# A change to a kernel

A Trainium2 kernel in raw Bass for eight cores. Each change is traced through the code before it is run; then its result is given, and at the end why.

## The inputs

From the reference program:

~~~python
D_MODEL = 1024
BATCH = 16
SEQ = 2048
DEPTH = 2
N_MIXERS = 2
EPS = 1e-6
LRU_WIDTH = 1280
LRU_BLOCKS = 10
LRU_BLOCK_W = LRU_WIDTH // LRU_BLOCKS
LRU_CONV = 4
LRU_C = 8.0
N_HEADS = 16
HEAD_DIM = 64
N_KV = 4
GROUP = N_HEADS // N_KV
N_BRANCH = 3
CMP_BLOCK = 32
CMP_STRIDE = 16
CMP_HIDDEN = 256
SEL_BLOCK = 64
N_SELECT = 8
WINDOW = 512
Q_BLOCK = 64
FORCED_BONUS = 1e4
NEG = -1e30
Q_COLS = N_HEADS * HEAD_DIM
KV_COLS = 2 * N_KV * HEAD_DIM
NSA_IN = Q_COLS + N_BRANCH * KV_COLS + N_BRANCH * N_HEADS
D_FF = 3072
FFN_CONV = 3
def setup_inputs(seed: int = 0) -> dict:
    key = jax.random.key(seed)
    ks = iter(jax.random.split(key, 32))
    n_a = len(range(0, DEPTH, N_MIXERS))
    n_b = len(range(1, DEPTH, N_MIXERS))
    def nrm(shape, scale):
        return jax.random.normal(next(ks), shape, jnp.float32) * scale
    def gain(shape):
        return 1.0 + nrm(shape, 0.05)
    x = nrm((BATCH, SEQ, D_MODEL), 1.0)
    lru_norm_g = gain((n_a, D_MODEL))
    lru_w_in = nrm((n_a, D_MODEL, 2 * LRU_WIDTH), D_MODEL ** -0.5)
    lru_conv_w = nrm((n_a, LRU_CONV, LRU_WIDTH), LRU_CONV ** -0.5)
    lru_conv_b = nrm((n_a, LRU_WIDTH), 0.02)
    lru_gate_w = nrm((n_a, 2, LRU_BLOCKS, LRU_BLOCK_W, LRU_BLOCK_W), LRU_BLOCK_W ** -0.5)
    lru_gate_b = nrm((n_a, 2, LRU_WIDTH), 0.1)
    a_c = jax.random.uniform(next(ks), (n_a, LRU_WIDTH), jnp.float32, 0.9, 0.999)
    s = a_c ** (1.0 / LRU_C)
    lru_a_param = jnp.log(s) - jnp.log1p(-s)
    lru_w_out = nrm((n_a, LRU_WIDTH, D_MODEL), LRU_WIDTH ** -0.5)
    nsa_norm_g = gain((n_b, D_MODEL))
    nsa_w_in = nrm((n_b, D_MODEL, NSA_IN), D_MODEL ** -0.5)
    nsa_cmp_pos = nrm((n_b, 2, CMP_BLOCK, HEAD_DIM), 0.1)
    nsa_cmp_w1 = nrm((n_b, 2, CMP_BLOCK * HEAD_DIM, CMP_HIDDEN), (CMP_BLOCK * HEAD_DIM) ** -0.5)
    nsa_cmp_b1 = nrm((n_b, 2, CMP_HIDDEN), 0.02)
    nsa_cmp_w2 = nrm((n_b, 2, CMP_HIDDEN, HEAD_DIM), CMP_HIDDEN ** -0.5)
    nsa_w_out = nrm((n_b, Q_COLS, D_MODEL), Q_COLS ** -0.5)
    ffn_norm_g = gain((DEPTH, D_MODEL))
    ffn_w_in = nrm((DEPTH, D_MODEL, 2 * D_FF), D_MODEL ** -0.5)
    ffn_conv_w = nrm((DEPTH, FFN_CONV, D_FF), FFN_CONV ** -0.5)
    ffn_conv_b = nrm((DEPTH, D_FF), 0.02)
    ffn_w_out = nrm((DEPTH, D_FF, D_MODEL), D_FF ** -0.5)
    final_norm_g = gain((D_MODEL,))
    return {"x": x, "lru_norm_g": lru_norm_g, "lru_w_in": lru_w_in, "lru_conv_w": lru_conv_w,
            "lru_conv_b": lru_conv_b, "lru_gate_w": lru_gate_w, "lru_gate_b": lru_gate_b,
            "lru_a_param": lru_a_param, "lru_w_out": lru_w_out, "nsa_norm_g": nsa_norm_g,
            "nsa_w_in": nsa_w_in, "nsa_cmp_pos": nsa_cmp_pos, "nsa_cmp_w1": nsa_cmp_w1,
            "nsa_cmp_b1": nsa_cmp_b1, "nsa_cmp_w2": nsa_cmp_w2, "nsa_w_out": nsa_w_out,
            "ffn_norm_g": ffn_norm_g, "ffn_w_in": ffn_w_in, "ffn_conv_w": ffn_conv_w,
            "ffn_conv_b": ffn_conv_b, "ffn_w_out": ffn_w_out, "final_norm_g": final_norm_g}
~~~

## The kernel

This version passes the check below. Parts that the changes do not touch are left out, as marked.

~~~python
import contextlib
import numpy as np
import concourse.bass as bass
import concourse.mybir as mybir
from concourse.bass_utils import run_bass_kernel_spmd
F32 = mybir.dt.float32
BF16 = mybir.dt.bfloat16
AF = mybir.ActivationFunctionType
ALU = mybir.AluOpType
D = 1024
KC = 8
NT = 2048
TT = 512
NTT = 4
HT = 1024
LW = 1280
LN = 10
DFF = 3072
FJ = 24
EPS = 1e-6
SLOPES = [2.0 ** (-8.0 * (h + 1) / 16.0) for h in range(16)]
def tsl(tt):
    return slice(tt * TT, (tt + 1) * TT)
class Queue:
    def __init__(self, e):
        self.e = e
        self.met = {}
    def wait_ge(self, sem, v):
        if v > self.met.get(sem.name, 0):
            self.e.wait_ge(sem, v)
            self.met[sem.name] = v
class K:
    pass
def declare(K, nseq):
    nc = K.nc
    def din(name, shape, dt=F32):
        return nc.dram_tensor(name, list(shape), dt, kind="ExternalInput").ap()
    K.xT = din("xT", [nseq, 128, KC, NT])
    K.gains = din("gains", [128, 5, KC])
    K.lru_win = din("lru_win", [LN, 128, KC, 256])
    K.lru_gw = din("lru_gw", [LN, 128, 2, 128])
    K.lru_wout = din("lru_wout", [LN, 128, D])
    K.lru_vec = din("lru_vec", [128, LN, 8])
    K.ffn_win = din("ffn_win", [2, FJ, 128, KC, 256])
    K.ffn_wout = din("ffn_wout", [2, FJ, 128, D])
    K.ffn_vec = din("ffn_vec", [128, 2, FJ, 4])
    K.nsa_wch = din("nsa_wch", [24, 128, KC, 128])
    K.nsa_wtok = din("nsa_wtok", [128, KC, 560])
    K.nsa_w1 = din("nsa_w1", [2, 128, 16, 256])
    K.nsa_posP = din("nsa_posP", [128, 2, 16])
    K.nsa_b1T = din("nsa_b1T", [128, 4])
    K.nsa_w2k = din("nsa_w2k", [128, 2, 64])
    K.nsa_w2v = din("nsa_w2v", [128, 2, 64])
    K.c_qrow = din("c_qrow", [9, 16, NT])
    K.c_krow = din("c_krow", [64, NT])
    K.c_kcrow = din("c_kcrow", [9, 128])
    K.c_maskD = din("c_maskD", [128, 128])
    K.c_maskE = din("c_maskE", [128, 128])
    K.c_maskC = din("c_maskC", [128, NT])
    K.c_negI = din("c_negI", [128, 128])
    K.c_keep = din("c_keep", [128, 16, 32])
    K.c_addc = din("c_addc", [128, 16, 32])
    K.c_ident = din("c_ident", [128, 128])
    K.c_ovl = din("c_ovl", [128, 33])
    K.outT = nc.dram_tensor("outT", [nseq, 128, KC, NT], F32, kind="ExternalOutput").ap()
def allocate(K, top):
    nc = K.nc
    def on(stack):
        return lambda name, shape, dt=F32: stack.enter_context(nc.sbuf_tensor(name, list(shape), dt))
    sb = on(top)
    K.hT = sb("hT", [128, KC, NT])
    K.xn = sb("xn", [128, KC, NT], BF16)
    K.ones = sb("ones", [128, 128], BF16)
    K.gn = sb("gn", [128, 5, KC])
    K.lvec = sb("lvec", [128, LN, 8])
    K.lca = sb("lca", [128, LN, 2])
    K.fvec = sb("fvec", [128, 2, FJ, 4])
    K.lgb = sb("lgb", [128, LN, 2])
    K.epsc = sb("epsc", [128, 1])
    K.quarter = sb("quarter", [128, 1])
    K.carry = sb("carry", [128, 1])
    K.lc = [sb("lc%d" % i, [128, LN]) for i in range(6)]
    K.pair = [top.enter_context(nc.psum_tensor("pp%d" % i, [128, 2 * TT], F32))[:] for i in range(4)]
    K.psum = [K.pair[i // 2][:, (i % 2) * TT:(i % 2 + 1) * TT] for i in range(8)]
    K.xo = K.xn[:].rearrange("p k t -> p (k t)").bitcast(F32).rearrange("p (b k t) -> p b k t", b=2, k=KC)
    K.norm_buffers = {}
    def for_norms(flat, *stages):
        sq = [flat[:, i * 1024:(i + 1) * 1024].rearrange("p (k t) -> p k t", k=2) for i in range(2)]
        rs = [flat[:, (2 + i) * 1024:(3 + i) * 1024].bitcast(F32) for i in range(2)]
        for gi in stages:
            K.norm_buffers[gi] = sq, rs
    with contextlib.ExitStack() as ph:
        sb = on(ph)
        K.l_win = [sb("l_win%d" % i, [128, KC, 256], BF16) for i in range(2)]
        K.l_gw = [sb("l_gw%d" % i, [128, 2, 128], BF16) for i in range(2)]
        K.l_wo = [sb("l_wo%d" % i, [128, D], BF16) for i in range(5)]
        hy = sb("l_hy", [128, 8, NT], BF16)
        K.l_hy = [hy[:, i] for i in range(8)]
        for_norms(hy[:, 3:5].rearrange("p b t -> p (b t)"), 0, 1)
        K.l_y = [sb("l_y%d" % i, [128, HT]) for i in range(3)]
        K.l_xc = [sb("l_xc%d" % i, [128, HT]) for i in range(4)]
        K.l_xcb = [sb("l_xcb%d" % i, [128, HT], BF16) for i in range(2)]
        K.l_r = [sb("l_r%d" % i, [128, HT]) for i in range(2)]
        K.l_ig = [sb("l_ig%d" % i, [128, HT]) for i in range(2)]
        K.l_m = [sb("l_m%d" % i, [128, HT]) for i in range(2)]
    with contextlib.ExitStack() as ph:
        sb = on(ph)
        K.f_win = [sb("f_win%d" % i, [128, KC, 256], BF16) for i in range(2)]
        K.f_wo = [sb("f_wo%d" % i, [128, D], BF16) for i in range(8)]
        K.f_act = [sb("f_act%d" % i, [128, NT], BF16) for i in range(8)]
        K.f_apad = [sb("f_apad%d" % i, [128, 2 + NT]) for i in range(2)]
        K.f_ac = [sb("f_ac%d" % i, [128, HT]) for i in range(3)]
# ... lines 113 to 115 left out
        sb = on(ph)
        K.wch = [sb("n_wch%d" % i, [128, KC, 128], BF16) for i in range(3)]
        K.keep = sb("n_keep", [128, 16, 32], BF16)
        K.addc = sb("n_addc", [128, 16, 32], BF16)
        K.KA = sb("n_KA", [128, 2, 4, NT], BF16)
        for_norms(K.KA[:].rearrange("p a b c -> p (a b c)")[:, 10240:14336], 3)
        K.KCT = sb("n_KCT", [128, 4, 128], BF16)
        K.VCa = sb("n_VCa", [128, 4, 97], BF16)
        K.Vaug = sb("n_Vaug", [128, 2, 16, 4, 65], BF16)
        K.gts = sb("n_gts", [128, 16, 48])
        K.QA = sb("n_QA", [128, 3, 4, TT], BF16)
        K.ident = sb("n_ident", [128, 128], BF16)
        K.negI = sb("n_negI", [128, 128], BF16)
        K.maskD = sb("n_maskD", [128, 128], BF16)
        K.maskE = sb("n_maskE", [128, 128], BF16)
# ... lines 131 to 141 left out
        sb = on(ph)
        K.maskC = sb("n_maskC", [128, NT], BF16)
        K.pT = [sb("n_pT%d" % i, [128, 2 * TT], BF16) for i in range(3)]
        K.otok = [sb("n_otok%d" % i, [128, 4, 256]) for i in range(2)]
        K.otokb = [sb("n_otokb%d" % i, [128, 4, 256], BF16) for i in range(2)]
        K.otmp = [sb("n_otmp%d" % i, [128, 4, 64]) for i in range(2)]
        K.rden = [sb("n_rden%d" % i, [128, 4, 1]) for i in range(2)]
        K.ff = [sb("n_ff%d" % i, [128, 4, 1]) for i in range(2)]
        K.imp = sb("n_imp", [128, 4, 32])
        K.itmp = [sb("n_itmp%d" % i, [128, 4, 32]) for i in range(2)]
        K.top8 = sb("n_top", [128, 4, 8])
        K.selbp = sb("n_selbp", [128, 4, 128], BF16)
        sb("n_gap", [128, 24])
        K.wtok = sb("n_wtok", [128, KC, 560], BF16)
        K.oTq = K.wtok[:].rearrange("p k c -> p (k c)")[:, 0:KC * TT].rearrange("p (k t) -> p k t", t=TT)
def semaphores(K, stack):
    def sem(name):
        return stack.enter_context(K.nc.semaphore(name))
    def sems(name, n):
        return [sem("%s%d" % (name, i)) for i in range(n)]
    K.d_const = sem("d_const")
    K.d_x, K.d_out = sems("d_x", 4), sems("d_out", 4)
    K.d_lwin, K.d_lgw, K.d_lwo = sems("d_lwin", 2), sems("d_lgw", 2), sems("d_lwo", 5)
    K.d_fwin, K.d_fwo = sems("d_fwin", 2), sems("d_fwo", 8)
    K.d_wch, K.d_qrow = sems("d_wch", 3), sems("d_qrow", 3)
    K.d_nw1, K.d_nw2, K.d_nb1, K.d_krow = sem("d_nw_a"), sem("d_nw_b"), sem("d_nb"), sem("d_krow")
    K.d_wtok, K.d_ntab, K.d_nkeep = sem("d_wtok"), sem("d_ntab"), sem("d_nkeep")
    K.setup, K.lcstep, K.act_lc = sem("setup"), sem("lcstep"), sem("act_lc")
    K.sq_done, K.ss_done, K.ln_done, K.rs_done, K.xn_done = sem("sq_done"), sem("ss_done"), sem("ln_done"), sem("rs_done"), sem("xn_done")
    K.l_tile = sem("l_tile")
    K.l_tap, K.l_cast, K.l_gelu, K.l_tanh = sem("l_tap"), sem("l_cast"), sem("l_gelu"), sem("l_tanh")
    K.l_asq, K.l_a, K.l_mult = sem("l_asq"), sem("l_a"), sem("l_mult")
    K.l_carry, K.l_conv, K.l_ix, K.l_ixm = sem("l_carry"), sem("l_conv"), sem("l_ix"), sem("l_ixm")
    K.l_scan, K.l_hy_done, K.l_resid = sem("l_scan"), sem("l_hy_done"), sem("l_resid")
    K.f_tile, K.f_eva, K.f_tap, K.f_gelu = sem("f_tile"), sem("f_eva"), sem("f_tap"), sem("f_gelu")
    K.f_padz, K.f_conv, K.f_act_done, K.f_resid = sem("f_padz"), sem("f_conv"), sem("f_act_done"), sem("f_resid")
    K.n_p, K.p_act, K.p_dve, K.n_set = sem("n_p"), sem("p_act"), sem("p_dve"), sem("n_set")
    K.c_score, K.c_exp, K.c_pv, K.sum_free = sem("c_score"), sem("c_exp"), sem("c_pv"), sem("sum_free")
    K.n_fill, K.fill_act, K.fill_dve = sem("n_fill"), sem("fill_act"), sem("fill_dve")
    K.sel_done, K.o_done, K.v_step = sem("sel_done"), sem("o_done"), sem("v_step")
    K.selz, K.n_pzero = sem("selz"), sem("n_pzero")
def norm_tile(s, gi, tt):
    return (5 * s + gi) * NTT + tt
def after_norm(K, s, gi, tt=NTT - 1):
    return (norm_tile(s, gi, tt) + 1) * KC
def before_norm(K, s, gi, tt):
    if gi == 0:
        return K.d_x[tt], 16 * (s + 1)
    if gi == 1:
        return K.l_resid, 32 * s + 16 + 4 * (tt + 1)
    if gi == 3:
        return K.fill_dve, s * N_FD + FILL_OF["w", tt, 7].dves
    return K.f_resid, 96 * (2 * s + gi // 4) + 80 + 4 * (tt + 1)
def norm_bank(K, gi, tt):
    return K.psum[(4 if gi == 3 else 6) + tt % 2]
def norm_scalar(K, act, s, gi, tt):
    n = norm_tile(s, gi, tt)
    sq, rs = K.norm_buffers[gi]
    to = rs[tt % len(rs)]
    act.wait_ge(*before_norm(K, s, gi, tt))
    for i in range(4):
        act.wait_ge(K.ss_done, 4 * n + i - 1)
        act.e.activation(out=sq[i % 2], in_=K.hT[:, 2 * i:2 * i + 2, tsl(tt)], func=AF.Square).then_inc(K.sq_done, 1)
    act.wait_ge(K.ss_done, 4 * n + 4)
    act.wait_ge(K.xn_done, KC * (n - len(rs) + 1))
    act.wait_ge(K.setup, 3)
    act.e.activation(out=to, in_=norm_bank(K, gi, tt), func=AF.Ln, scale=1.0 / D, bias=K.epsc[:]).then_inc(K.ln_done, 1)
    act.wait_ge(K.ln_done, n + 1)
    act.e.activation(out=to, in_=to, func=AF.Exp, scale=-0.5).then_inc(K.rs_done, 1)
def norm_tensor(K, pe, s, gi, tt):
    n = norm_tile(s, gi, tt)
    ps = norm_bank(K, gi, tt)
    sq, rs = K.norm_buffers[gi]
    pe.wait_ge(K.setup, 3)
    pe.wait_ge(K.ln_done, n - 1)
    for i in range(4):
        pe.wait_ge(K.sq_done, 4 * n + i + 1)
        for j in range(2):
            mm = pe.e.matmul(ps[:], lhsT=K.ones[:], rhs=sq[i % 2][:, j, :], start=(i == 0 and j == 0), stop=(i == 3 and j == 1))
        mm.then_inc(K.ss_done, 1)
def norm_vector(K, dve, s, gi, tt):
    n = norm_tile(s, gi, tt)
    sq, rs = K.norm_buffers[gi]
    dve.wait_ge(K.d_const, 48)
    dve.wait_ge(*before_norm(K, s, gi, tt))
    if gi == 0 and s > 0:
        for t in range(NTT):
            dve.wait_ge(K.d_out[t], 16 * s)
    if gi == 4 and tt >= 2:
        dve.wait_ge(K.d_out[tt - 2], 16 * (s + 1))
    dve.wait_ge(K.rs_done, n + 1)
    for kc in range(KC):
        to = K.xo[:, tt % 2, kc, :] if gi == 4 else K.xn[:, kc, tsl(tt)]
        dve.e.scalar_tensor_tensor(out=to, in0=K.hT[:, kc, tsl(tt)], scalar=K.gn[:, gi, kc:kc + 1],
                                   in1=rs[tt % len(rs)], op0=ALU.mult, op1=ALU.mult).then_inc(K.xn_done, 1)
def consts_scalar(K, act):
    act.wait_ge(K.d_const, 48)
    act.e.activation(out=K.lc[0][:], in_=K.lvec[:, :, 7], func=AF.Abs).then_inc(K.act_lc, 1)
    act.wait_ge(K.act_lc, 1)
    act.e.activation(out=K.lc[1][:], in_=K.lc[0][:], func=AF.Exp, scale=-1.0).then_inc(K.act_lc, 1)
    act.wait_ge(K.act_lc, 2)
    act.e.activation(out=K.lc[2][:], in_=K.lc[1][:], func=AF.Ln, bias=1.0).then_inc(K.act_lc, 1)
def consts_vector(K, dve):
    e, t = dve.e, K.lc
# ... lines 246 to 249 left out
    dve.wait_ge(K.act_lc, 2)
    e.tensor_scalar(out=t[3][:], in0=t[1][:], scalar1=1.0 / 3.0, scalar2=-0.5, op0=ALU.mult, op1=ALU.add).then_inc(K.lcstep, 1)
    dve.wait_ge(K.lcstep, 1)
    e.tensor_tensor(out=t[3][:], in0=t[3][:], in1=t[1][:], op=ALU.mult).then_inc(K.lcstep, 1)
    dve.wait_ge(K.lcstep, 2)
    e.tensor_scalar(out=t[3][:], in0=t[3][:], scalar1=1.0, scalar2=None, op0=ALU.add).then_inc(K.lcstep, 1)
    dve.wait_ge(K.lcstep, 3)
    e.tensor_tensor(out=t[3][:], in0=t[3][:], in1=t[1][:], op=ALU.mult).then_inc(K.lcstep, 1)
    e.tensor_single_scalar(out=t[4][:], in_=t[1][:], scalar=0.03, op=ALU.is_lt).then_inc(K.lcstep, 1)
    dve.wait_ge(K.lcstep, 5)
    dve.wait_ge(K.act_lc, 3)
    e.tensor_tensor(out=t[3][:], in0=t[3][:], in1=t[2][:], op=ALU.subtract).then_inc(K.lcstep, 1)
    dve.wait_ge(K.lcstep, 6)
    e.tensor_tensor(out=t[3][:], in0=t[3][:], in1=t[4][:], op=ALU.mult).then_inc(K.lcstep, 1)
    dve.wait_ge(K.lcstep, 7)
    e.tensor_tensor(out=t[3][:], in0=t[3][:], in1=t[2][:], op=ALU.add).then_inc(K.lcstep, 1)
    e.tensor_scalar(out=t[5][:], in0=K.lvec[:, :, 7], scalar1=-1.0, scalar2=0.0, op0=ALU.mult, op1=ALU.max).then_inc(K.lcstep, 1)
    dve.wait_ge(K.lcstep, 9)
    e.tensor_tensor(out=t[3][:], in0=t[3][:], in1=t[5][:], op=ALU.add).then_inc(K.lcstep, 1)
    dve.wait_ge(K.lcstep, 10)
    e.tensor_scalar(out=K.lca[:, :, 0], in0=t[3][:], scalar1=-4.0, scalar2=None, op0=ALU.mult).then_inc(K.lcstep, 1)
    e.tensor_scalar(out=K.lca[:, :, 1], in0=t[3][:], scalar1=-8.0, scalar2=None, op0=ALU.mult).then_inc(K.lcstep, 1)
    e.tensor_scalar(out=K.lgb[:], in0=K.lvec[:, :, 5:7], scalar1=0.5, scalar2=None, op0=ALU.mult).then_inc(K.lcstep, 1)
def lru_order():
    order = []
    def tile(what, a, b, pair):
        order.append((what, a, b, pair))
    o = 0
    for n in range(LN + 1):
        if n == 0:
            for u in range(2):
                tile("x", 0, u, u)
                tile("y", 0, u, 2 + u)
            continue
        if n < LN:
            for u in range(2):
                tile("x", n, u, u)
        for u in range(2):
            tile("r", n - 1, u, 2)
            tile("i", n - 1, u, 3)
        if n < LN:
            for u in range(2):
                tile("y", n, u, 2 + u)
        if 6 <= n <= 8:
            for _ in range(6 if n < 8 else 4):
                tile("o", 0, o, o % 2)
                o += 1
    for i in range(16):
        tile("o", 1, i, i % 3)
    return order
LRU_TILES = lru_order()
LRU_N = len(LRU_TILES)
LRU_AT = {t[:3]: i for i, t in enumerate(LRU_TILES)}
def lru_conv(s, n, u):
    return 9 * (s * LN + n) + (3 if u == 0 else 9)
def lru_taken(K, s, tile):
    what, a, b = tile[:3]
    U = s * 2 * LN + 2 * a + b
    if what == "x":
        return K.l_conv, lru_conv(s, a, 1) - (1 if b == 0 else 0)
    if what == "y":
        return K.l_gelu, U + 1
    if what in ("r", "i"):
        return K.l_tanh, 2 * U + (1 if what == "r" else 2)
    return K.l_resid, 32 * s + 16 * a + b + 1
def lru_done(s, what, a, b):
    return LRU_N * s + LRU_AT[what, a, b] + 1
def usl(u):
    return slice(u * HT, (u + 1) * HT)
def lru_tensor(K, pe, s):
    e = pe.e
    last = {}
    for what, a, b, pair in LRU_TILES:
        if (what, a, b) == ("x", 0, 1):
            norm_tensor(K, pe, s, 0, 2)
            norm_tensor(K, pe, s, 0, 3)
        if what == "o" and (a, b) == (1, 8):
            pe.wait_ge(K.l_gelu, 2 * LN * (s + 1))
            norm_tensor(K, pe, s, 1, 0)
        if what == "o" and (a, b) == (1, 12):
            norm_tensor(K, pe, s, 1, 1)
        ps = K.pair[pair]
        if pair in last:
            pe.wait_ge(*lru_taken(K, s, last[pair]))
        else:
            if s > 0:
                pe.wait_ge(K.f_resid, 192 * s)
            if pair == 3:
                pe.wait_ge(K.ln_done, norm_tile(s, 0, 4))
        last[pair] = (what, a, b)
        if what in ("x", "y"):
            pe.wait_ge(K.d_lwin[a % 2], 16 * (5 * s + a // 2 + 1))
            col = 128 if what == "x" else 0
            for t in range(2):
                tt = 2 * b + t
                pe.wait_ge(K.xn_done, after_norm(K, s, 0, tt))
                for kc in range(KC):
                    mm = e.matmul(ps[:, tsl(t)], lhsT=K.l_win[a % 2][:, kc, col:col + 128], rhs=K.xn[:, kc, tsl(tt)], start=(kc == 0), stop=(kc == KC - 1))
        elif what in ("r", "i"):
            pe.wait_ge(K.d_lgw[a % 2], 16 * (5 * s + a // 2 + 1))
            pe.wait_ge(K.l_cast, s * 2 * LN + 2 * a + b + 1)
            for t in range(2):
                mm = e.matmul(ps[:, tsl(t)], lhsT=K.l_gw[a % 2][:, 0 if what == "r" else 1, :], rhs=K.l_xcb[b][:, tsl(t)], start=True, stop=True)
        else:
            tt, mp = b // 4, b % 4
            for j in range(5):
                pe.wait_ge(K.d_lwo[j], 16 * (2 * s + a + 1))
            pe.wait_ge(K.l_hy_done, s * 2 * LN + 2 * (5 * a + 4) + tt // 2 + 1)
            for h in range(2):
                m = 2 * mp + h
                for j in range(5):
                    mm = e.matmul(ps[:, tsl(h)], lhsT=K.l_wo[j][:, m * 128:(m + 1) * 128], rhs=K.l_hy[(5 * a + j) % 8][:, tsl(tt)], start=(j == 0), stop=(j == 4))
        mm.then_inc(K.l_tile, 1)
    norm_tensor(K, pe, s, 1, 2)
    norm_tensor(K, pe, s, 1, 3)
def lru_scalar(K, act, s):
    e = act.e
    for n in range(LN + 1):
        m = n - 1
        if n < LN:
            for u in range(2):
                if n == 0 and u == 1:
                    norm_scalar(K, act, s, 0, 2)
                    norm_scalar(K, act, s, 0, 3)
                U = s * 2 * LN + 2 * n + u
                act.wait_ge(K.l_tile, lru_done(s, "x", n, u))
                if n >= 2:
                    act.wait_ge(K.l_ix, U - 3)
                e.activation(out=K.l_xc[(2 * n + u) % 4][:], in_=K.pair[u], func=AF.Identity, scale=K.lvec[:, n, 3:4], bias=K.lvec[:, n, 4:5]).then_inc(K.l_tap, 1)
        if n >= 1:
            for u in range(2):
                U = s * 2 * LN + 2 * m + u
                for g, to in enumerate((K.l_r, K.l_ig)):
                    act.wait_ge(K.l_tile, lru_done(s, "r" if g == 0 else "i", m, u))
                    act.wait_ge(K.lcstep, 13)
                    if m >= 1:
                        act.wait_ge(K.l_hy_done, U - 1)
                    e.activation(out=to[u][:], in_=K.pair[2 + g], func=AF.Tanh, scale=0.5, bias=K.lgb[:, m, g:g + 1]).then_inc(K.l_tanh, 1)
            for u in range(2):
                U = s * 2 * LN + 2 * m + u
                act.wait_ge(K.l_tanh, 2 * U + 1)
                if m >= 1:
                    act.wait_ge(K.l_ixm, U - 1)
                e.activation(out=K.l_m[u][:], in_=K.l_r[u][:], func=AF.Exp, scale=K.lca[:, m, 1:2], bias=K.lca[:, m, 1:2]).then_inc(K.l_asq, 1)
                e.activation(out=K.l_r[u][:], in_=K.l_r[u][:], func=AF.Exp, scale=K.lca[:, m, 0:1], bias=K.lca[:, m, 0:1]).then_inc(K.l_a, 1)
            for u in range(2):
                U = s * 2 * LN + 2 * m + u
                act.wait_ge(K.l_asq, U + 1)
                e.activation(out=K.l_m[u][:], in_=K.l_m[u][:], func=AF.Sqrt, scale=-0.25, bias=K.quarter[:]).then_inc(K.l_mult, 1)
        if n < LN:
            for u in range(2):
                act.wait_ge(K.l_conv, lru_conv(s, n, u))
                if n >= 1:
                    act.wait_ge(K.l_tile, lru_done(s, "i", m, u))
                e.activation(out=K.l_xcb[u][:], in_=K.l_xc[(2 * n + u) % 4][:], func=AF.Identity).then_inc(K.l_cast, 1)
            for u in range(2):
                k = 2 * n + u
                act.wait_ge(K.l_tile, lru_done(s, "y", n, u))
                if k >= 3:
                    act.wait_ge(K.l_hy_done, s * 2 * LN + k - 2)
                e.activation(out=K.l_y[k % 3][:], in_=K.pair[2 + u], func=AF.Gelu_apprx_tanh).then_inc(K.l_gelu, 1)
    for tt in range(NTT):
        norm_scalar(K, act, s, 1, tt)
def lru_vector(K, dve, s):
    e = dve.e
    def conv(n, u):
        ps, xc = K.pair[u], K.l_xc[(2 * n + u) % 4]
        at = lru_conv(s, n, u) - (3 if u == 0 else 6)
        dve.wait_ge(K.l_tap, s * 2 * LN + 2 * n + u + 1)
        for back in (1, 2, 3):
            w = K.lvec[:, n, 3 - back:4 - back]
            if u == 1:
                dve.wait_ge(K.l_conv, at)
                e.scalar_tensor_tensor(out=xc[:, 0:back], in0=K.pair[0][:, HT - back:HT], scalar=w, in1=xc[:, 0:back], op0=ALU.mult, op1=ALU.add).then_inc(K.l_conv, 1)
                at += 1
            else:
                dve.wait_ge(K.l_conv, at)
            e.scalar_tensor_tensor(out=xc[:, back:HT], in0=ps[:, 0:HT - back], scalar=w, in1=xc[:, back:HT], op0=ALU.mult, op1=ALU.add).then_inc(K.l_conv, 1)
            at += 1
    def intake(m, u):
        U = s * 2 * LN + 2 * m + u
        dve.wait_ge(K.l_tanh, 2 * U + 2)
        dve.wait_ge(K.l_conv, lru_conv(s, m, u))
        e.scalar_tensor_tensor(out=K.l_ig[u][:], in0=K.l_ig[u][:], scalar=1.0, in1=K.l_xc[(2 * m + u) % 4][:], op0=ALU.add, op1=ALU.mult).then_inc(K.l_ix, 1)
    def resid(G, b):
        tt, mp = b // 4, b % 4
        i = LRU_AT["o", G, b]
        dve.wait_ge(K.l_tile, LRU_N * s + i + 1)
        if G == 1:
            dve.wait_ge(K.l_resid, 32 * s + b + 1)
        dst = K.hT[:, 2 * mp:2 * mp + 2, tsl(tt)]
        src = K.pair[LRU_TILES[i][3]].rearrange("p (m t) -> p m t", m=2)
        e.tensor_tensor(out=dst, in0=dst, in1=src, op=ALU.add).then_inc(K.l_resid, 1)
    def scan(m, u):
        U = s * 2 * LN + 2 * m + u
        r, ig = K.l_r[u], K.l_ig[u]
        dve.wait_ge(K.l_mult, U + 1)
        dve.wait_ge(K.l_ix, U + 1)
        e.tensor_tensor(out=ig[:], in0=ig[:], in1=K.l_m[u][:], op=ALU.mult).then_inc(K.l_ixm, 1)
        dve.wait_ge(K.l_a, U + 1)
        dve.wait_ge(K.l_ixm, U + 1)
        if u == 1:
            dve.wait_ge(K.l_carry, s * LN + m + 1)
        e.tensor_tensor_scan(out=r[:], data0=r[:], data1=ig[:], initial=(0.0 if u == 0 else K.carry[:]), op0=ALU.mult, op1=ALU.add).then_inc(K.l_scan, 1)
        dve.wait_ge(K.l_scan, U + 1)
        if u == 0:
            e.tensor_copy(out=K.carry[:], in_=r[:, HT - 1:HT]).then_inc(K.l_carry, 1)
        dve.wait_ge(K.l_gelu, U + 1)
        if m >= 8:
            dve.wait_ge(K.l_tile, lru_done(s, "o", 0, 15))
        e.tensor_tensor(out=K.l_hy[m % 8][:, usl(u)], in0=r[:], in1=K.l_y[(2 * m + u) % 3][:], op=ALU.mult).then_inc(K.l_hy_done, 1)
    o = 0
    for n in range(LN + 1):
        for u in range(2):
            if n == 0 and u == 1:
                norm_vector(K, dve, s, 0, 2)
                norm_vector(K, dve, s, 0, 3)
            if n < LN:
                conv(n, u)
            if n >= 1:
                intake(n - 1, u)
        if n >= 1:
            for u in range(2):
                if 6 <= n <= 8:
                    for _ in range(3 if n < 8 else 2):
                        resid(0, o)
                        o += 1
                scan(n - 1, u)
    for b in range(8):
        resid(1, b)
    norm_vector(K, dve, s, 1, 0)
    for b in range(8, 12):
        resid(1, b)
    norm_vector(K, dve, s, 1, 1)
    for b in range(12, 16):
        resid(1, b)
    norm_vector(K, dve, s, 1, 2)
    norm_vector(K, dve, s, 1, 3)
def lru_gpsimd(K, pool, s):
    e = pool.e
    for n in range(LN):
        b = n % 2
        if n >= 2:
            pool.wait_ge(K.l_tile, lru_done(s, "y", n - 2, 1))
        elif s > 0:
            pool.wait_ge(K.f_tile, FFN_N * (2 * s - 1) + FFN_AT["b", FJ - 1, 1] + 1)
        e.dma_start(out=K.l_win[b][:], in_=K.lru_win[n]).then_inc(K.d_lwin[b], 16)
        if n >= 2:
            pool.wait_ge(K.l_tile, lru_done(s, "i", n - 2, 1))
        elif s > 0:
            pool.wait_ge(K.f_resid, 192 * s)
        e.dma_start(out=K.l_gw[b][:], in_=K.lru_gw[n]).then_inc(K.d_lgw[b], 16)
        if n < 5:
            e.dma_start(out=K.l_wo[n][:], in_=K.lru_wout[n]).then_inc(K.d_lwo[n], 16)
    pool.wait_ge(K.l_tile, lru_done(s, "o", 0, 15))
    for n in range(5):
        e.dma_start(out=K.l_wo[n][:], in_=K.lru_wout[5 + n]).then_inc(K.d_lwo[n], 16)
def ffn_order():
    order = []
    for j in range(FJ):
        for u in range(2):
            order += [("a", j, u), ("b", j, u)]
        if j % 4 == 3 and j >= 7:
            order += [("o", j // 4 - 1, i) for i in range(16)]
    out = [t + (i % 4,) for i, t in enumerate(order)]
    return out + [("o", 5, i, i % 3) for i in range(16)]
FFN_TILES = ffn_order()
FFN_N = len(FFN_TILES)
FFN_AT = {t[:3]: i for i, t in enumerate(FFN_TILES)}
def ffn_taken(K, Z, tile):
    what, a, b = tile[:3]
    if what == "a":
        return K.f_tap, 48 * Z + 2 * a + b + 1
    if what == "b":
        return K.f_act_done, 48 * Z + 2 * a + b + 1
    return K.f_resid, 96 * Z + 16 * a + b + 1
def ffn_done(Z, what, a, b):
    return FFN_N * Z + FFN_AT[what, a, b] + 1
def ffn_tensor(K, pe, s, L):
    e, Z = pe.e, 2 * s + L
    last = {}
    for what, a, b, pair in FFN_TILES:
# ... lines 532 to 536 left out
        ps = K.pair[pair]
        if pair in last:
            pe.wait_ge(*ffn_taken(K, Z, last[pair]))
        elif L == 0:
            pe.wait_ge(K.l_resid, 32 * (s + 1))
# ... lines 542 to 549 left out
        last[pair] = (what, a, b)
        if what in ("a", "b"):
# ... lines 552 to 571 left out
def ffn_scalar(K, act, s, L):
    e, Z = act.e, 2 * s + L
    def gelu(k):
        act.wait_ge(K.f_conv, 2 * (48 * Z + k) + 2)
        e.activation(out=K.f_ac[k % 3][:], in_=K.f_ac[k % 3][:], func=AF.Gelu_apprx_tanh).then_inc(K.f_gelu, 1)
    for k in range(2 * FJ):
        j, u = k // 2, k % 2
        ps = K.pair[FFN_TILES[FFN_AT["a", j, u]][3]]
        act.wait_ge(K.f_tile, ffn_done(Z, "a", j, u))
        if j >= 2:
            act.wait_ge(K.f_conv, 2 * (48 * Z + 2 * (j - 2) + 1) + 2)
        e.activation(out=K.f_apad[j % 2][:, 2 + u * HT:2 + (u + 1) * HT], in_=ps, func=AF.Identity).then_inc(K.f_eva, 1)
        if k >= 3:
            act.wait_ge(K.f_act_done, 48 * Z + k - 2)
        e.activation(out=K.f_ac[k % 3][:], in_=ps, func=AF.Identity, scale=K.fvec[:, L, j, 2:3], bias=K.fvec[:, L, j, 3:4]).then_inc(K.f_tap, 1)
        if k >= 1 and not (k % 8 == 0 and k >= 16):
            gelu(k - 1)
        if k % 8 == 7 and k >= 15:
            gelu(k)
    for tt in range(NTT):
        norm_scalar(K, act, s, 2 + 2 * L, tt)
def ffn_vector(K, dve, s, L):
    e, Z = dve.e, 2 * s + L
    def times(k):
        j, u = k // 2, k % 2
        ps = K.pair[FFN_TILES[FFN_AT["b", j, u]][3]]
        dve.wait_ge(K.f_gelu, 48 * Z + k + 1)
        dve.wait_ge(K.f_tile, ffn_done(Z, "b", j, u))
        if j >= 8:
            dve.wait_ge(K.f_tile, ffn_done(Z, "o", j // 4 - 2, 15))
        e.tensor_tensor(out=K.f_act[j % 8][:, usl(u)], in0=K.f_ac[k % 3][:], in1=ps, op=ALU.mult).then_inc(K.f_act_done, 1)
    def resid(G, b):
        tt, mp = b // 4, b % 4
        i = FFN_AT["o", G, b]
        dve.wait_ge(K.f_tile, FFN_N * Z + i + 1)
        if G >= 1:
            dve.wait_ge(K.f_resid, 96 * Z + 16 * (G - 1) + b + 1)
        dst = K.hT[:, 2 * mp:2 * mp + 2, tsl(tt)]
        src = K.pair[FFN_TILES[i][3]].rearrange("p (m t) -> p m t", m=2)
        e.tensor_tensor(out=dst, in0=dst, in1=src, op=ALU.add).then_inc(K.f_resid, 1)
    dve.wait_ge(*((K.l_resid, 32 * (s + 1)) if L == 0 else (K.fill_dve, N_FD * (s + 1))))
    for i in range(2):
        e.memset(K.f_apad[i][:, 0:2], 0.0).then_inc(K.f_padz, 1)
    for k in range(2 * FJ):
# ... lines 616 to 618 left out
        for i, c in enumerate((1, 0)):
            dve.wait_ge(K.f_conv, 2 * (48 * Z + k) + i)
            e.scalar_tensor_tensor(out=K.f_ac[k % 3][:], in0=K.f_apad[j % 2][:, c + u * HT:c + (u + 1) * HT], scalar=K.fvec[:, L, j, c:c + 1],
                                   in1=K.f_ac[k % 3][:], op0=ALU.mult, op1=ALU.add).then_inc(K.f_conv, 1)
        if k >= 1 and not (k % 8 == 0 and k >= 16):
            times(k - 1)
# ... lines 625 to 639 left out
def ffn_gpsimd(K, pool, s, L):
    Z = 2 * s + L
# ... lines 642 to 656 left out
P_TILES = [(kind, c, tt) for tt in range(NTT) for kind, c in (("kv", 0), ("kv", 1), ("kk", 0))] + [("kk", 1, tt) for tt in range(NTT)] + \
# ... lines 658 to 661 left out
P_AT = {t: i for i, t in enumerate(P_TILES)}
P_N = len(P_TILES)
def p_takes(tile):
    kind, a, b = tile
    if kind == "kv":
# ... lines 667 to 678 left out
P_ACT = [sum(p_takes(t)[0] for t in P_TILES[:i + 1]) for i in range(P_N)]
P_DVE = [sum(p_takes(t)[1] for t in P_TILES[:i + 1]) for i in range(P_N)]
def p_emptied(K, q, s, tile):
    i = P_AT[tile]
    q.wait_ge(K.p_act, s * P_ACT[-1] + P_ACT[i])
    q.wait_ge(K.p_dve, s * P_DVE[-1] + P_DVE[i])
WCH_HERE = [0, 1, 12, 13, 2, 3, 14, 15, 4, 5, 6, 7]
def last_of_chunk(u):
    c = WCH_HERE[u]
    return ("kv", c, 3) if c < 4 else ("kk", c - 12, 3) if c >= 12 else ("q", (u - 8) // 2, (u - 8) % 2)
def wch_landed(K, s, u):
    before = sum(1 for v in range(N_WCH) if v % 3 == u % 3) * s
    return K.d_wch[u % 3], 16 * (before + u // 3 + 1)
def nsa1_tensor(K, pe, s):
    e = pe.e
    def bank(tile):
        i = P_AT[tile]
        if i >= 8:
            p_emptied(K, pe, s, P_TILES[i - 8])
        else:
            pe.wait_ge(K.f_resid, 192 * s + 96)
            if i >= 6:
                pe.wait_ge(K.ln_done, norm_tile(s, 2, 4))
        return K.psum[i % 8]
# ... lines 703 to 761 left out
def kv_halves(K, ps, a, tt, h):
    g = 2 * (a % 2) + h
    src = ps[h * 64:h * 64 + 64].rearrange("p (c f o) -> p o f c", f=8, o=2)
    return [(K.KVs[o * 64:o * 64 + 64, g, :, 32 * tt:32 * tt + 32], src[:, o]) for o in range(2)]
def nsa1_scalar(K, act, s):
    e = act.e
    for i, (kind, a, b) in enumerate(P_TILES):
        ps = K.psum[i % 8]
        if p_takes((kind, a, b))[0]:
            act.wait_ge(K.n_p, P_N * s + i + 1)
        if kind == "kv":
            if a >= 2:
                act.wait_ge(K.n_p, P_N * s + P_AT["hid", 0, 1] + 1)
            for out, src in kv_halves(K, ps, a, b, 0):
                e.activation(out=out, in_=src, func=AF.Identity).then_inc(K.p_act, 1)
        elif kind == "kk":
            e.activation(out=K.KA[0:64, a // 2, 2 * (a % 2), tsl(b)], in_=ps[0:64], func=AF.Identity).then_inc(K.p_act, 1)
        elif kind == "hid":
            act.wait_ge(K.p_dve, s * P_DVE[-1] + P_DVE[P_AT["cv", 0, 0]])
            if a == 1:
                act.wait_ge(K.n_p, P_N * s + P_AT["hid", 1, 1] + 1)
            e.activation(out=K.ghb[a][:, b, :], in_=ps[:, 0:508], func=AF.Gelu_apprx_tanh, bias=K.cbias[:, 2 * a + b:2 * a + b + 1]).then_inc(K.p_act, 1)
        elif kind == "v" and a % 2 == 0:
            e.activation(out=K.Vaug[:, :, a, :, 0:64], in_=ps[:].rearrange("p (b g d) -> p b g d", b=2, g=4), func=AF.Identity).then_inc(K.p_act, 1)
        elif kind == "w2" and a == 1:
            act.wait_ge(K.n_set, 7 * (s + 1))
            e.activation(out=K.VCa[0:127, :, 0:64], in_=ps[0:127, 0:256].rearrange("p (g d) -> p g d", d=64), func=AF.Identity).then_inc(K.p_act, 1)
        elif kind == "q":
            out, src = queries_out(K, a, b, ps)[0]
            e.activation(out=out, in_=src, func=AF.Identity, scale=0.125).then_inc(K.p_act, 1)
        elif kind == "gt":
            e.activation(out=K.gts[:, 8 * a:8 * a + 8, :], in_=ps[:, 0:384].rearrange("p (t c) -> p t c", c=48), func=AF.Sigmoid).then_inc(K.p_act, 1)
def nsa1_vector(K, dve, s):
    e = dve.e
# ... lines 796 to 799 left out
    for i, (kind, a, b) in enumerate(P_TILES):
        ps = K.psum[i % 8]
# ... lines 802 to 808 left out
        elif kind == "kk":
            e.tensor_copy(out=K.KA[0:64, a // 2, 2 * (a % 2) + 1, tsl(b)], in_=ps[64:128]).then_inc(K.p_dve, 1)
        elif kind == "cv":
            dve.wait_ge(K.n_set, 7 * s + 3)
# ... lines 813 to 825 left out
def query_rows(K, pool, s, k):
    qt, g = STEPS[k]
    pool.e.dma_start(out=K.QA[64:73, k % 3], in_=K.c_qrow[:, 4 * g:4 * g + 4, tsl(qt)]).then_inc(K.d_qrow[k % 3], 16)
# ... lines 829 to 864 left out
def nsa1_sync(K, sp, s):
    sp.wait_ge(K.xn_done, after_norm(K, s, 2))
    sp.e.dma_start(out=K.ovl[:], in_=K.c_ovl).then_inc(K.d_nb1, 16)
    sp.e.dma_start(out=K.b1T[:], in_=K.nsa_b1T).then_inc(K.d_nb1, 16)
STEPS = [(qt, g) for qt in range(NTT) for g in range(4)]
class Piece:
    def __init__(self, kind, r, kt, s0, s1, mask=None):
        self.kind, self.r, self.kt, self.s0, self.s1, self.mask = kind, r, kt, s0, s1, mask
        self.width = 128 * (s1 - s0 + 1)
def head_banks(qt, r):
    def sel(d):
        return Piece("s", r, 4 * qt + d, d, 3, "D")
    def win(d):
        return Piece("w", r, 4 * qt + d, d, 3, "D")
    def edge(d):
        return Piece("w", r, 4 * qt - 4 + d, 0, d, "E")
# ... lines 881 to 889 left out
def step_banks(qt):
    out = []
    for r in (0, 2):
        first, half0 = head_banks(qt, r)
        half1, second = head_banks(qt, r + 1)
        out += first + ([half0 + half1] if qt else []) + second
    return out
class Chunk:
    def __init__(self, k, banks):
        self.k, self.pieces = k, []
        for b, bank in enumerate(banks):
            off = b * TT
            for p in bank:
                p.off = off
                off += p.width
                self.pieces.append(p)
def attention_chunks():
    out = []
    def cmp_chunks(k):
        for r in (0, 2):
            out.append(Chunk(k, [[Piece("c", r, 0, 0, 3, "C")], [Piece("c", r + 1, 0, 0, 3, "C")]]))
# ... lines 911 to 918 left out
CHUNKS = attention_chunks()
N_CH = len(CHUNKS)
# ... lines 921 to 933 left out
SUM_OF, N_SUM = open_sums()
for _c, _ch in enumerate(CHUNKS):
    _ch.n = _c
LAST_OF = {}
CMP_LAST = {}
# ... lines 939 to 944 left out
    def __init__(self, kind, a, b, on_act):
        self.kind, self.a, self.b, self.on_act = kind, a, b, on_act
        self.n = 4 if kind in ("ot", "selt") else 8
def plan():
    fills, order = [], []
    def whole(f):
        fills.append(f)
        order.append(("fill", f, 0, f.n))
# ... lines 953 to 996 left out
PLAN, FILLS = plan()
N_FILL = len(FILLS)
def number_fills():
    a = d = 0
    u = len(WCH_HERE)
    for i, f in enumerate(FILLS):
        ops = 2 if f.kind == "q" else 1
        a, d = (a + ops, d) if f.on_act else (a, d + ops)
        f.i, f.acts, f.dves = i, a, d
        if f.kind in ("q", "w"):
            f.u = u
            u += 1
    return a, d, u
N_FA, N_FD, N_WCH = number_fills()
RING = {f.u: f for f in FILLS if f.kind in ("q", "w")}
FILL_OF = {(f.kind, f.a, f.b): f for f in FILLS}
def fill_emptied(K, q, s, f):
    q.wait_ge(K.fill_act, s * N_FA + f.acts)
    q.wait_ge(K.fill_dve, s * N_FD + f.dves)
# ... lines 1016 to 1099 left out
def queries_out(K, k, j, ps):
    return [(K.QA[0:64, k % 3, 2 * j + h, :], ps[h * 64:h * 64 + 64]) for h in range(2)]
# ... lines 1102 to 1126 left out
    for tt in range(NTT):
# ... lines 1128 to 1132 left out
    def then(ins):
        ins.then_inc(K.v_step, 1)
        steps[0] += 1
        return steps[0]
    def buffers_free(p):
        if p.sum >= 2:
            sem, n = ended[p.sum - 2]
            dve.wait_ge(sem, n)
            dve.wait_ge(K.sum_free, s * N_SUM + p.sum - 1)
# ... lines 1142 to 1236 left out
N_STEP = 16 * (4 * 4 + 3) + 16 * 4 * (2 * 2 + 1) + 16 * 6
# ... lines 1238 to 1251 left out
def tensor_program(K, nseq):
    pe = Queue(K.nc.tensor)
    for s in range(nseq):
        for tt in range(2):
            norm_tensor(K, pe, s, 0, tt)
        lru_tensor(K, pe, s)
        ffn_tensor(K, pe, s, 0)
        nsa1_tensor(K, pe, s)
        nsa2_tensor(K, pe, s)
        ffn_tensor(K, pe, s, 1)
def scalar_program(K, nseq):
    act = Queue(K.nc.scalar)
    consts_scalar(K, act)
    for s in range(nseq):
        for tt in range(2):
            norm_scalar(K, act, s, 0, tt)
        lru_scalar(K, act, s)
        ffn_scalar(K, act, s, 0)
        nsa1_scalar(K, act, s)
        nsa2_scalar(K, act, s)
        ffn_scalar(K, act, s, 1)
def vector_program(K, nseq):
    dve = Queue(K.nc.vector)
    consts_vector(K, dve)
    for s in range(nseq):
        for tt in range(2):
            norm_vector(K, dve, s, 0, tt)
        lru_vector(K, dve, s)
        ffn_vector(K, dve, s, 0)
        nsa1_vector(K, dve, s)
        nsa2_vector(K, dve, s)
        ffn_vector(K, dve, s, 1)
def gpsimd_program(K, nseq):
    pool = Queue(K.nc.gpsimd)
    for s in range(nseq):
        lru_gpsimd(K, pool, s)
        ffn_gpsimd(K, pool, s, 0)
        nsa1_gpsimd(K, pool, s)
        nsa2_gpsimd(K, pool, s)
        ffn_gpsimd(K, pool, s, 1)
# ... lines 1292 to 1297 left out
        for tt in range(NTT):
# ... lines 1299 to 1303 left out
    for tt in range(NTT):
        sp.wait_ge(K.xn_done, after_norm(K, nseq - 1, 4, tt))
        sp.e.dma_start(out=K.outT[nseq - 1, :, :, tsl(tt)], in_=K.xo[:, tt % 2]).then_inc(K.d_out[tt], 16)
    for tt in range(NTT):
        sp.wait_ge(K.d_out[tt], 16 * nseq)
def build(nseq=2):
    K.nc = nc = bass.Bass("TRN2", target_bir_lowering=False)
    declare(K, nseq)
    with contextlib.ExitStack() as st:
        semaphores(K, st)
        allocate(K, st)
        sync_program(K, nseq)
        gpsimd_program(K, nseq)
        tensor_program(K, nseq)
        scalar_program(K, nseq)
        vector_program(K, nseq)
    return nc
# ... lines 1321 to 1339 left out
def nsa_host(inp):
    f = np.ascontiguousarray
    w = {}
    W = inp["nsa_w_in"][0]
    Wr = W.reshape(KC, 128, 2608)
    def chunk(cols):
        return Wr[:, :, cols].transpose(1, 0, 2)
# ... lines 1347 to 1370 left out
def bf16_parts(v):
    parts = []
    rest = np.asarray(v, np.float64)
    for _ in range(3):
        bits = rest.astype(np.float32).view(np.uint32)
        bits = (bits + 0x7FFF + ((bits >> 16) & 1)) & np.uint32(0xFFFF0000)
        parts.append(bits.astype(np.uint32).view(np.float32))
        rest = rest - parts[-1].astype(np.float64)
    return parts
def const_tables():
    c = {}
    HUGE = -30000.0
# ... lines 1383 to 1419 left out
_CACHE = {}
# ... lines 1421 to 1434 left out
~~~

## The check

Each version is built for the chip and then run in the instruction-level simulator with its race detector on. The run must end, and the outputs must be finite and agree with the reference within bounds. A version can fail by a data race, a semaphore race, a deadlock, NaN or inf, wrong values, a read of memory that it has not written, or a refusal by the build. The simulator fills memory that was never written with NaN and refuses most reads of bytes that still belong to an earlier tile.

## Change 1, to the kernel above

~~~diff
--- before.py
+++ after.py
@@ -93,7 +93,7 @@
         sb = on(ph)
         K.l_win = [sb("l_win%d" % i, [128, KC, 256], BF16) for i in range(2)]
         K.l_gw = [sb("l_gw%d" % i, [128, 2, 128], BF16) for i in range(2)]
-        K.l_wo = [sb("l_wo%d" % i, [128, D], BF16) for i in range(5)]
+        K.l_wo = [sb("l_wo%d" % i, [128, D], BF16) for i in range(6)]
         hy = sb("l_hy", [128, 8, NT], BF16)
         K.l_hy = [hy[:, i] for i in range(8)]
         for_norms(hy[:, 3:5].rearrange("p b t -> p (b t)"), 0, 1)
@@ -161,7 +161,7 @@
         return [sem("%s%d" % (name, i)) for i in range(n)]
     K.d_const = sem("d_const")
     K.d_x, K.d_out = sems("d_x", 4), sems("d_out", 4)
-    K.d_lwin, K.d_lgw, K.d_lwo = sems("d_lwin", 2), sems("d_lgw", 2), sems("d_lwo", 5)
+    K.d_lwin, K.d_lgw, K.d_lwo = sems("d_lwin", 2), sems("d_lgw", 2), sems("d_lwo", 6)
     K.d_fwin, K.d_fwo = sems("d_fwin", 2), sems("d_fwo", 8)
     K.d_wch, K.d_qrow = sems("d_wch", 3), sems("d_qrow", 3)
     K.d_nw1, K.d_nw2, K.d_nb1, K.d_krow = sem("d_nw_a"), sem("d_nw_b"), sem("d_nb"), sem("d_krow")
@@ -270,6 +270,9 @@
     e.tensor_scalar(out=K.lca[:, :, 0], in0=t[3][:], scalar1=-4.0, scalar2=None, op0=ALU.mult).then_inc(K.lcstep, 1)
     e.tensor_scalar(out=K.lca[:, :, 1], in0=t[3][:], scalar1=-8.0, scalar2=None, op0=ALU.mult).then_inc(K.lcstep, 1)
     e.tensor_scalar(out=K.lgb[:], in0=K.lvec[:, :, 5:7], scalar1=0.5, scalar2=None, op0=ALU.mult).then_inc(K.lcstep, 1)
+GROUP = [range(0, 4), range(4, 10)]
+O_TILES = {5: 3, 6: 3, 7: 3, 8: 3, 9: 4}
+BEGUN = 4
 def lru_order():
     order = []
     def tile(what, a, b, pair):
@@ -281,25 +284,35 @@
                 tile("x", 0, u, u)
                 tile("y", 0, u, 2 + u)
             continue
+        px = 0 if n == 1 else 2 * ((n - 1) % 2)
+        pg = 2 - px
         if n < LN:
             for u in range(2):
-                tile("x", n, u, u)
+                tile("x", n, u, px + u)
+        else:
+            for i in range(2):
+                tile("p", 1, i, px + i)
         for u in range(2):
-            tile("r", n - 1, u, 2)
-            tile("i", n - 1, u, 3)
+            tile("r", n - 1, u, pg)
+            tile("i", n - 1, u, pg + 1)
+        for _ in range(O_TILES.get(n, 0)):
+            tile("o", 0, o, pg + o % 2)
+            o += 1
         if n < LN:
             for u in range(2):
-                tile("y", n, u, 2 + u)
-        if 6 <= n <= 8:
-            for _ in range(6 if n < 8 else 4):
-                tile("o", 0, o, o % 2)
-                o += 1
-    for i in range(16):
-        tile("o", 1, i, i % 3)
+                tile("y", n, u, px + u)
+        else:
+            for i in range(2, BEGUN):
+                tile("p", 1, i, pg + i % 2)
+    for i in range(BEGUN):
+        tile("o", 1, i, px + i if i < 2 else pg + i % 2)
+    for i in range(BEGUN, 16):
+        tile("o", 1, i, (2, 0, 1)[i % 3])
     return order
 LRU_TILES = lru_order()
 LRU_N = len(LRU_TILES)
 LRU_AT = {t[:3]: i for i, t in enumerate(LRU_TILES)}
+LRU_PAIR = {t[:3]: t[3] for t in LRU_TILES}
 def lru_conv(s, n, u):
     return 9 * (s * LN + n) + (3 if u == 0 else 9)
 def lru_taken(K, s, tile):
@@ -314,6 +327,8 @@
     return K.l_resid, 32 * s + 16 * a + b + 1
 def lru_done(s, what, a, b):
     return LRU_N * s + LRU_AT[what, a, b] + 1
+def lru_wout_there(K, s, n):
+    return (K.d_lwo[n % 6], 16 * (2 * s + n // 6 + 1)) if n % 6 < 4 else (K.d_lwo[n % 6], 16 * (s + 1))
 def usl(u):
     return slice(u * HT, (u + 1) * HT)
 def lru_tensor(K, pe, s):
@@ -330,7 +345,8 @@
             norm_tensor(K, pe, s, 1, 1)
         ps = K.pair[pair]
         if pair in last:
-            pe.wait_ge(*lru_taken(K, s, last[pair]))
+            if last[pair][0] != "p":
+                pe.wait_ge(*lru_taken(K, s, last[pair]))
         else:
             if s > 0:
                 pe.wait_ge(K.f_resid, 192 * s)
@@ -352,13 +368,17 @@
                 mm = e.matmul(ps[:, tsl(t)], lhsT=K.l_gw[a % 2][:, 0 if what == "r" else 1, :], rhs=K.l_xcb[b][:, tsl(t)], start=True, stop=True)
         else:
             tt, mp = b // 4, b % 4
-            for j in range(5):
-                pe.wait_ge(K.d_lwo[j], 16 * (2 * s + a + 1))
-            pe.wait_ge(K.l_hy_done, s * 2 * LN + 2 * (5 * a + 4) + tt // 2 + 1)
+            blocks = list(GROUP[a])
+            begun = a == 1 and b < BEGUN
+            now = blocks[:-1] if what == "p" else blocks[-1:] if begun else blocks
+            for n in now:
+                pe.wait_ge(*lru_wout_there(K, s, n))
+            pe.wait_ge(K.l_hy_done, s * 2 * LN + 2 * now[-1] + tt // 2 + 1)
             for h in range(2):
                 m = 2 * mp + h
-                for j in range(5):
-                    mm = e.matmul(ps[:, tsl(h)], lhsT=K.l_wo[j][:, m * 128:(m + 1) * 128], rhs=K.l_hy[(5 * a + j) % 8][:, tsl(tt)], start=(j == 0), stop=(j == 4))
+                for n in now:
+                    mm = e.matmul(ps[:, tsl(h)], lhsT=K.l_wo[n % 6][:, m * 128:(m + 1) * 128], rhs=K.l_hy[n % 8][:, tsl(tt)],
+                                  start=(n == blocks[0]), stop=(n == blocks[-1]))
         mm.then_inc(K.l_tile, 1)
     norm_tensor(K, pe, s, 1, 2)
     norm_tensor(K, pe, s, 1, 3)
@@ -375,7 +395,7 @@
                 act.wait_ge(K.l_tile, lru_done(s, "x", n, u))
                 if n >= 2:
                     act.wait_ge(K.l_ix, U - 3)
-                e.activation(out=K.l_xc[(2 * n + u) % 4][:], in_=K.pair[u], func=AF.Identity, scale=K.lvec[:, n, 3:4], bias=K.lvec[:, n, 4:5]).then_inc(K.l_tap, 1)
+                e.activation(out=K.l_xc[(2 * n + u) % 4][:], in_=K.pair[LRU_PAIR["x", n, u]], func=AF.Identity, scale=K.lvec[:, n, 3:4], bias=K.lvec[:, n, 4:5]).then_inc(K.l_tap, 1)
         if n >= 1:
             for u in range(2):
                 U = s * 2 * LN + 2 * m + u
@@ -384,7 +404,7 @@
                     act.wait_ge(K.lcstep, 13)
                     if m >= 1:
                         act.wait_ge(K.l_hy_done, U - 1)
-                    e.activation(out=to[u][:], in_=K.pair[2 + g], func=AF.Tanh, scale=0.5, bias=K.lgb[:, m, g:g + 1]).then_inc(K.l_tanh, 1)
+                    e.activation(out=to[u][:], in_=K.pair[LRU_PAIR["r" if g == 0 else "i", m, u]], func=AF.Tanh, scale=0.5, bias=K.lgb[:, m, g:g + 1]).then_inc(K.l_tanh, 1)
             for u in range(2):
                 U = s * 2 * LN + 2 * m + u
                 act.wait_ge(K.l_tanh, 2 * U + 1)
@@ -407,20 +427,20 @@
                 act.wait_ge(K.l_tile, lru_done(s, "y", n, u))
                 if k >= 3:
                     act.wait_ge(K.l_hy_done, s * 2 * LN + k - 2)
-                e.activation(out=K.l_y[k % 3][:], in_=K.pair[2 + u], func=AF.Gelu_apprx_tanh).then_inc(K.l_gelu, 1)
+                e.activation(out=K.l_y[k % 3][:], in_=K.pair[LRU_PAIR["y", n, u]], func=AF.Gelu_apprx_tanh).then_inc(K.l_gelu, 1)
     for tt in range(NTT):
         norm_scalar(K, act, s, 1, tt)
 def lru_vector(K, dve, s):
     e = dve.e
     def conv(n, u):
-        ps, xc = K.pair[u], K.l_xc[(2 * n + u) % 4]
+        ps, xc = K.pair[LRU_PAIR["x", n, u]], K.l_xc[(2 * n + u) % 4]
         at = lru_conv(s, n, u) - (3 if u == 0 else 6)
         dve.wait_ge(K.l_tap, s * 2 * LN + 2 * n + u + 1)
         for back in (1, 2, 3):
             w = K.lvec[:, n, 3 - back:4 - back]
             if u == 1:
                 dve.wait_ge(K.l_conv, at)
-                e.scalar_tensor_tensor(out=xc[:, 0:back], in0=K.pair[0][:, HT - back:HT], scalar=w, in1=xc[:, 0:back], op0=ALU.mult, op1=ALU.add).then_inc(K.l_conv, 1)
+                e.scalar_tensor_tensor(out=xc[:, 0:back], in0=K.pair[LRU_PAIR["x", n, 0]][:, HT - back:HT], scalar=w, in1=xc[:, 0:back], op0=ALU.mult, op1=ALU.add).then_inc(K.l_conv, 1)
                 at += 1
             else:
                 dve.wait_ge(K.l_conv, at)
@@ -469,13 +489,15 @@
             if n >= 1:
                 intake(n - 1, u)
         if n >= 1:
-            for u in range(2):
-                if 6 <= n <= 8:
-                    for _ in range(3 if n < 8 else 2):
-                        resid(0, o)
-                        o += 1
-                scan(n - 1, u)
-    for b in range(8):
+            for _ in range(O_TILES.get(n, 0)):
+                resid(0, o)
+                o += 1
+            scan(n - 1, 0)
+            if n == LN:
+                for b in range(4):
+                    resid(1, b)
+            scan(n - 1, 1)
+    for b in range(4, 8):
         resid(1, b)
     norm_vector(K, dve, s, 1, 0)
     for b in range(8, 12):
@@ -499,11 +521,11 @@
         elif s > 0:
             pool.wait_ge(K.f_resid, 192 * s)
         e.dma_start(out=K.l_gw[b][:], in_=K.lru_gw[n]).then_inc(K.d_lgw[b], 16)
-        if n < 5:
+        if n < 6:
             e.dma_start(out=K.l_wo[n][:], in_=K.lru_wout[n]).then_inc(K.d_lwo[n], 16)
     pool.wait_ge(K.l_tile, lru_done(s, "o", 0, 15))
-    for n in range(5):
-        e.dma_start(out=K.l_wo[n][:], in_=K.lru_wout[5 + n]).then_inc(K.d_lwo[n], 16)
+    for n in range(6, LN):
+        e.dma_start(out=K.l_wo[n % 6][:], in_=K.lru_wout[n]).then_inc(K.d_lwo[n % 6], 16)
 def ffn_order():
     order = []
     for j in range(FJ):
~~~

### Trace

1. The diff by hunk.
- `l_wo` grows from 5 to 6 SBUF buffers, and every LRU-phase buffer after it shifts by 2048 bytes per partition.
- `d_lwo` grows to 6 semaphores.
- `GROUP`, `O_TILES` and `BEGUN` are new. The output groups become blocks 0-3 and 4-9.
- `lru_order` swaps PSUM pairs per block and adds "p" tiles (partial sums).
- `LRU_PAIR` and `lru_wout_there` are new.
- `lru_tensor` skips the wait after a "p" tile, and takes its blocks, weights and `l_hy` from `GROUP`.
- `lru_scalar` and `lru_vector` look up pairs through `LRU_PAIR`; the residual order changes, with `resid(1, 0..3)` moved between the two last scans.
- `lru_gpsimd` loads 6 weights early and 4 late.

2. Space. Persistent: hT 65536 + xn 32768 + ones 256 + gn 160 + lvec 320 + lca 80 + fvec 768 + lgb 80 + three scalars 12 + lc 240 = 100220. LRU phase: l_win 8192 + l_gw 1024 + l_wo 12288 + hy 32768 + l_y 12288 + l_xc 16384 + l_xcb 4096 + r, ig, m 24576 = 111616. The total is 211836. The Trainium skill's SBUF page gives 224 KiB less a 16 KiB scratch, 212992 bytes. It fits with about 1.1 KiB left.

3. Pair schedule.
- n=0: x on 0,1; y on 2,3.
- n=1: px=0, pg=2; x on 0,1, r/i on 2,3, y on 0,1.
- n=2: px=2, pg=0; x on 2,3, r/i on 0,1, y on 2,3.
- n=5: px=0, pg=2; o0, o1, o2 on 2,3,2; y on 0,1.
- n=9: px=0, pg=2; o12..o15 on 2,3,2,3.
- n=10: px=2, pg=0; p0, p1 on 2,3; r/i on 0,1; p2, p3 on 0,1; then o(1,0..3) on 2,3,0,1; then o(1,4) on 0, o(1,5) on 1, o(1,6) on 2, and so on.

Since pg(n) = px(n-1), r(n-1) waits for `l_gelu` of y(n-1). y(n) waits for `l_conv` of x(n): for u=0 the count is `lru_conv(s, a, 1) - 1`, the eighth of nine, which is the last read of pair x(n,0)'s tail. x(n) waits for `l_tanh`, or for `l_resid` after o tiles. All are covered by `lru_taken`.

4. Does y(n) waiting for conv(n,1) make a cycle? DVE runs conv(n,0), intake(n-1,0), conv(n,1), intake(n-1,1). Intake needs `l_tanh` of n-1, whose r/i tiles PE issues before o and y. At n=5, o2 needs resid(0,0), and DVE reaches resid after intake(4,1). scan(4,0) then needs only ACT work and an earlier gelu. No cycle.

5. "p" accumulation. p(1,0) runs blocks 4..8 with `start=(n == blocks[0])`; o(1,0) adds block 9 on the same pair with stop. Between them r/i use pairs 0,1, in other banks. For p2 on pair 0, the wait is `l_tanh` of r(9,1). `if last[pair][0] != "p"` skips a wait only for PE following PE in the same accumulation. p waits `l_hy_done` 2*8+0+1 = 17 and o(1,0) waits 19. DVE gives 19 in scan(9,0), before `resid(1, 0..3)`, so no cycle there.

6. Weights. Blocks 0..5 go to slots 0..5, and 6..9 to slots 0..3 after `lru_done(s, "o", 0, 15)`. Group 0 reads slots 0..3 only, so that wait suffices. The counts are 16*(2s+1) and 16*(2s+2) for slots 0..3, and 16*(s+1) for 4 and 5, matching two loads and one load per s. The FFN-phase waits that cover the shifted overlay are partly left out.

7. Norm stage 1 banks: `norm_bank` is psum 6/7, which is pair 3. Pair 3's last tile is now o(1,1), read by resid(1,1). The retained `l_gelu` wait before o(1,8) no longer covers that reader. However, `norm_tensor` waits `sq_done`, and ACT's Square first waits `l_resid` 32s+16+4, which includes resid(1,1). Closed.

8. `l_hy` slots. Group 0 reads hy[0..3]. Block 8 overwrites hy[0] after o(0,15), by `if m >= 8`. Group 1 reads `K.l_hy[n % 8]` for n=4..9, namely hy[4], 5, 6, 7, 0, 1. The former group 1 (blocks 5..9) read 5, 6, 7, 0, 1. The new member is hy[4]. Who else writes hy[4]? `for_norms(hy[:, 3:5]..., 0, 1)` is unchanged: flat columns 0..2047 are hy[3] and hold sq; rs[0] is flat 2048..3071, which is hy[4][0:1024]; rs[1] is flat 3072..4095, which is hy[4][1024:2048]. Stage 0 ends before block 4 is written. Stage 1 runs during the group-1 o tiles, so those need checking.

9. Stage 1, tt=0. ACT's Square writes hy[3], no longer read once group 0 is done. Ln writes rs[0] after `ss_done` 4n+4 from the `norm_tensor` that PE issues before o(1,8). The skill's TensorE page has matmuls completing in program order, so p(1,0..3) and o(1,0..7), the readers of tokens 0..1023, are finished. This one is safe.

10. Stage 1, tt=1. ACT writes `to = rs[1]`, hy[4] columns 1024..2047. Its waits are:
- `before_norm`: `l_resid` 32s+16+8, so resid(1,7);
- `ss_done` 4n+4, raised by PE's `norm_tensor(K, pe, s, 1, 1)` before o(1,12);
- `xn_done` KC*(n-1), met when stage 0 is finished and tile (1,0) normalised;
- `setup` 3.

None involves o(1,12..15). Those tiles have tt=3 and read `K.l_hy[4][:, tsl(3)]`, columns 1536..2047, as rhs for n=4. PE issues o(1,12) directly after that norm, waiting only for pair 2's o(1,9) residual. So the Ln on ACT (and the Exp after it) overwrites bytes that the four tiles on PE still have to read.

11. Is there some later ordering? o(1,12..15) wait on `d_lwo`, `l_hy_done` 20 and `l_resid`. None of these is raised by the Ln or orders it after the reads. o(1,13) on pair 0 waits for resid(1,10), and so on. DVE runs norm_vector(1,1) between resid 11 and resid 12, so resid 12 waits for `rs_done` of tt=1. That means Ln and Exp complete before resid(1,12) is applied, and o(1,15) (pair 2, behind resid(1,12)) reads hy[4] certainly after the overwrite. Block 4's values are then lost there, whatever the timing of o(1,12).

12. Weighing. Pair rotation, partial sums, weight slots and space all close. The fault is hy[4] as the rs[1] buffer of stage 1 while group 1 now reads block 4 from it. The ACT write is unordered against o(1,12)'s read, so the race detector should report it first; with the race ignored, the sums for tokens 1536..2047 would be wrong. The forecast is a data race.

Verdict before the run: it fails with a data race (chance of passing: 4 in 100).

### Result

The version produced NaN or inf.

~~~text
NonfiniteError: l_hy has 384 nan elements, 0.5859375%
~~~

## Trying a fix

Step 10 found it: rs[1] of stage 1 lies in `l_hy` block 4, columns 1024..2047, and o(1,12..15) still read columns 1536..2047. The percentage gives a 128 x 512 operand, one `tsl(3)` slice. The 384 elements fit three columns over 128 partitions: fp32 halves read as bf16. Blocks 2 and 3 are free by then.

~~~diff
--- before.py
+++ after.py
@@ -97,5 +97,5 @@
         hy = sb("l_hy", [128, 8, NT], BF16)
         K.l_hy = [hy[:, i] for i in range(8)]
-        for_norms(hy[:, 3:5].rearrange("p b t -> p (b t)"), 0, 1)
+        for_norms(hy[:, 2:4].rearrange("p b t -> p (b t)"), 0, 1)
         K.l_y = [sb("l_y%d" % i, [128, HT]) for i in range(3)]
         K.l_xc = [sb("l_xc%d" % i, [128, HT]) for i in range(4)]
~~~

Group 1 reads slots 4, 5, 6, 7, 0 and 1, so slots 2 and 3 are dead once group 0 is done, which the `l_resid` wait of stage 1 covers. Stage 0 ends before block 2 is written. The space total stays 211836 bytes, and the norm bytes still lie under `f_act[1]` to `f_act[3]`, whose first writes follow `f_tile`. The risk left is a hidden fault in pair rotation or in a left-out wait for the shifted weights. Chance of passing: 90 in 100.

The patched version passed the check.

The pass confirms that moving the norm views off the slots that group 1 reads cures the fault; the patched version was not run on a chip. It gives up nothing of the change. The forecast's "still lie under `f_act[1]` to `f_act[3]`" holds for the patched version; only its "still" does not hold of the failing version, whose views reached 1024 bytes into `f_act[4]`. Its left-out wait for shifted weights was named only as a risk, on unprinted lines.

## Why change 1 failed

A scratch view over an `l_hy` slot may be written only when no matmul still has to read the values that those bytes hold; a matmul that reads the slot after it has been filled again does no harm, as with norm stage 0. The slots read are set by `GROUP` through `K.l_hy[n % 8]`. Before the change group 1 read slots 5, 6, 7, 0 and 1, so slots 3 and 4 were free for norm stage 1. The `K.ones` matmul gives every partition the same value, so a bad column is bad on all of them. By the code, a chip would also multiply the overwritten data (not run).

The trace in hindsight. Steps 8 to 11 reached the cause, but step 10 misreads one wait: `xn_done` KC*(n-1) is met when stage 0 is finished and does not require tile (1,0), which would be KC*n. Step 3 also passes over x(1), which follows x(0) on pairs 0 and 1 and so waits for `l_conv`, not `l_tanh` or `l_resid`. Neither slip touches the cause. Step 12 went wrong: "the race detector should report it first". It ranked the race, Ln against o(1,12), above a NaN in the overwritten data, which by step 11 o(1,15) reads after Ln and Exp on any schedule. It also assumed without checking that overwritten data would be finite: "the sums for tokens 1536..2047 would be wrong".

The line `.bitcast(F32)` in `for_norms` shows otherwise. 254 of 65536 bit patterns are bf16 NaNs, so 256 low halves give about one NaN column per such read if their bits are spread evenly. NaN was therefore likely over several sequences, though not certain; the tiles o(1,12..15) of one sequence all read the same columns. The overlap with o(1,12) is unordered in the failing version; the run reported the NaN instead.

To carry over. When a regrouping extends which blocks a late matmul reads, recheck every scratch view laid over those blocks; where the view has a wider dtype, count NaN from its reinterpreted low halves as a likely result.
